# A change to a kernel

A Trainium2 kernel in raw Bass. Each change is traced through the code before it is run; then its result is given, and at the end why.

## The inputs

From the reference program:

~~~python
D_MODEL = 1024
BATCH = 1
SEQ = 256
DEPTH = 1
CHUNK = 64
Q_BLOCK = 128
DSA_HEADS = 8
DSA_HEAD_DIM = D_MODEL // DSA_HEADS
IDX_HEADS = 8
IDX_DIM = 64
IDX_TOPK_MAX = 256
GLA_HEADS = 4
GLA_DK = D_MODEL // 2 // GLA_HEADS
GLA_DV = D_MODEL // GLA_HEADS
GATE_RANK = 16
GATE_TAU = 16.0
N_EXPERTS = 32
TOP_K = 4
D_FF = D_MODEL
SWIGLU_LIMIT = 7.0
SWIGLU_ALPHA = 1.702
EXPERT_BLOCK = 128
EPS = 1e-6
IN_SIZES = (DSA_HEADS * DSA_HEAD_DIM, DSA_HEADS * DSA_HEAD_DIM, DSA_HEADS * DSA_HEAD_DIM,
            IDX_HEADS * IDX_DIM, IDX_DIM, IDX_HEADS,
            GLA_HEADS * GLA_DK, GLA_HEADS * GLA_DK, GLA_HEADS * GLA_DV, GLA_HEADS * GLA_DV,
            GATE_RANK, D_MODEL, D_MODEL)
IN_WIDTH = sum(IN_SIZES)
kernel_name = 'hybrid_dsa_gla_moe_adaln_block'
_drawn_inputs = setup_inputs
def setup_inputs(seed: int = 0) -> dict:
    key = jax.random.key(seed)
    ks = jax.random.split(key, 24)
    D = D_MODEL
    def nrm(k, shape, scale):
        return jax.random.normal(k, shape, jnp.float32) * scale
    return {
        'x': nrm(ks[0], (BATCH, SEQ, D), 1.0),
        'c': nrm(ks[1], (BATCH, D), 1.0),
        'w_ada': nrm(ks[2], (DEPTH, D, 6 * D), D ** -0.5),
        'b_ada': nrm(ks[3], (DEPTH, 6 * D), 0.02),
        'norm1_g': 1.0 + nrm(ks[4], (DEPTH, D), 0.02),
        'w_in': nrm(ks[5], (DEPTH, D, IN_WIDTH), D ** -0.5),
        'w_gate_lr': nrm(ks[6], (DEPTH, GATE_RANK, GLA_HEADS * GLA_DK), GATE_RANK ** -0.5),
        'b_gate': nrm(ks[7], (DEPTH, GLA_HEADS * GLA_DK), 0.1),
        'gla_norm_g': 1.0 + nrm(ks[8], (DEPTH, GLA_DV), 0.02),
        'w_branch_a': nrm(ks[9], (DEPTH, DSA_HEADS * DSA_HEAD_DIM, D), (DSA_HEADS * DSA_HEAD_DIM) ** -0.5),
        'w_branch_b': nrm(ks[10], (DEPTH, GLA_HEADS * GLA_DV, D), (GLA_HEADS * GLA_DV) ** -0.5),
        'w_out': nrm(ks[11], (DEPTH, D, D), D ** -0.5),
        'norm2_g': 1.0 + nrm(ks[12], (DEPTH, D), 0.02),
        'router_w': nrm(ks[13], (DEPTH, D, N_EXPERTS), D ** -0.5),
        'router_b': nrm(ks[14], (DEPTH, N_EXPERTS), 0.01),
        'w_gate_up': nrm(ks[15], (DEPTH, N_EXPERTS, D, 2 * D_FF), D ** -0.5),
        'b_gate_up': nrm(ks[16], (DEPTH, N_EXPERTS, 2 * D_FF), 0.02),
        'w_down': nrm(ks[17], (DEPTH, N_EXPERTS, D_FF, D), D_FF ** -0.5),
        'b_down': nrm(ks[18], (DEPTH, N_EXPERTS, D), 0.02),
        'final_g': 1.0 + nrm(ks[19], (D,), 0.02),
    }
def setup_inputs(seed=0):
    import zlib
    import numpy as np
    out = dict(_drawn_inputs(seed))
    spreads = {}
    factors = {'gla_norm_g': 3.889,
     'b_gate_up': 6.732,
     'b_down': 8.0,
     'final_g': 7.897,
     'router_b': 3.764}
    for name, (base, spread) in spreads.items():
        noise = np.random.default_rng([zlib.crc32(name.encode()), seed]).standard_normal(out[name].shape)
        drawn = base * np.exp(spread * noise) if base else spread * noise
        out[name] = __import__('jax').numpy.asarray(drawn.astype(out[name].dtype))
    for name, factor in factors.items():
        out[name] = (out[name] * factor).astype(out[name].dtype)
    return out
~~~

## The kernel

This version passes the check below. Parts that the changes do not touch are left out, as marked.

~~~python
import itertools
import math
from contextlib import ExitStack
import concourse.bass as bass
from concourse import mybir
F32 = mybir.dt.float32
I32 = mybir.dt.int32
BF16 = mybir.dt.bfloat16
ALU = mybir.AluOpType
ACT = mybir.ActivationFunctionType
AX = mybir.AxisListType
ds = bass.ds
P = 128
CHUNK = 64
EPS = 1e-6
IDX_DIM = 64
GATE_TAU = 16.0
TOP_K = 4
# ... lines 19 to 23 left out
PAD = -2.0e38
SLOTS = 64
PLAN = (
# ... lines 27 to 44 left out
NUMBER = {name: n for n, (name, _) in enumerate(PLAN)}
# ... lines 46 to 59 left out
def hybrid_block(nc, x, c, w_ada, b_ada, norm1_g, w_in, w_gate_lr, b_gate, gla_norm_g, w_branch_a, w_branch_b, w_out,
                 norm2_g, router_w, router_b, w_gate_up, b_gate_up, w_down, b_down, final_g, out):
    _, T, D = x.shape
    TT, KT = T // P, D // P
# ... lines 64 to 66 left out
    DV = D // GH
    NCH = T // CHUNK
    RANK = w_gate_lr.shape[1]
    E = w_gate_up.shape[1]
# ... lines 71 to 84 left out
    with ExitStack() as ctx:
        KB = 1024
        base = 16512
        def sb(name, at_kb, shape, dt=F32):
            return nc.alloc_sbuf_tensor_at(name, shape, dt, offset=base + int(at_kb * KB))
        def sem(name):
            return ctx.enter_context(nc.semaphore(name))
# ... lines 92 to 102 left out
        S = [None, sb("S1", 72, [P, GH * DV]), sb("S2", 84, [P, GH * DV]), sb("S3", 92, [P, GH * DV])]
# ... lines 104 to 112 left out
        h2 = sb("h2", 112, [P, TT, D])
# ... lines 114 to 121 left out
        yb = sb("yb", 144, [P, TT, D])
        bgu = sb("bgu", 144, [3 * E, 2 * D])
        xn = sb("xn", 152, [P, TT, D])
        rel = [sb(f"rel{i}", 152 + 2 * i, [P, 512]) for i in range(2)]
# ... lines 126 to 132 stand in the diff
        prob = [sb(f"prob{i}", 168 + 2 * i, [P, 512]) for i in range(4)]
        probT = [sb(f"probT{i}", 176 + 2 * i, [P, 512]) for i in range(4)]
        gt1 = sb("gt1", 168, [P, D])
        sc2g = sb("sc2g", 172, [P, D])
        sh2 = sb("sh2", 176, [P, D])
# ... lines 138 to 144 left out
        fgb = sb("fgb", 190, [P, D])
        ident = sb("ident", 194, [P, P])
        ones = sb("ones", 194.5, [P, P])
        before = sb("before", 195, [P, P])
# ... lines 149 to 181 left out
        rs = small("rs", [P, 8])
        rt_a = small("rt_a", [P, 8])
        rt_b = small("rt_b", [P, 8])
        lg = sb("lg", 184, [P, TT, E + TOP_K])
# ... lines 186 to 188 left out
        chosen = sb("chosen", 189, [P, TT, 3, E])
# ... lines 190 to 192 left out
        slot_id = sb("slot_id", 186.25, [P, TT, E])
        blocks = sb("blocks", 186.5, [P, E])
        blk_t = sb("blk_t", 186.75, [P, E])
# ... lines 196 to 202 stand in the diff
        cb = small("cb", [P, E])
        first_used = small("first_used", [1, 1], I32)
        table = small("table", [1, 2 * (MAXB + 1) + 2 * E + 1], I32)
# ... lines 206 to 209 left out
        place_of = small("place_of", [3 * E, E])
        key_row = sb("key_row", 187, [P, E])
        ranks = sb("ranks", 188, [P, TT, E])
        dump = sb("dump", 188.75, [3 * E, E])
        over_col = sb("over_col", 187.25, [3 * E, T // SLOTS])
        by_rank = sb("by_rank", 149.25, [E, E])
        blocks_w = sb("blocks_w", 132, [E, 3 * E])
# ... lines 217 to 219 left out
        blocks_col, key_col, rank_col, place_col, place16, first_col, first1, end_col = (
# ... lines 221 to 230 left out
        part = [sb(f"part{i}", at, [P, TT, D], BF16) for i, at in enumerate((120, 124, 190))]
        left = [sb("left0", 132, [P, D]), sb("left1", 138, [P, D])]
        slot_no = sb("slot_no", 146.5, [P, SLOTS])
        weighed = sb("weighed", 140, [P, D])
        zrow = sb("zrow", 148.25, [1, 512], BF16)
# ... lines 236 to 240 left out
        actT = sb("actT", 140, [P, 4, P])
        ysb = sb("ysb", 142, [P, 512])
        sel = sb("sel", 144, [P, TT, SLOTS])
# ... lines 244 to 251 stand in the diff
        ident16 = small("ident16", [P, P], BF16)
        selwT = sb("selwT", 145.5, [P, T])
        wT = sb("wT", 147, [P, P])
        esel = sb("esel", 148, [3 * E, SLOTS], BF16)
# ... lines 256 to 259 left out
        bank = [ctx.enter_context(nc.psum_tensor(f"bank{i}", [P, 512], F32)) for i in range(8)]
        sum_bank = [[bank[6], bank[7]], [bank[0], bank[1]]]
        gu_bank = [bank[4], bank[3]]
        x_bank, a_bank = bank[2], bank[5]
        tile_full = sem("tile_full")
        out_act = sem("out_act")
        out_dve = sem("out_dve")
# ... lines 267 to 269 left out
        g2_in, fg_in, brow_in = sem("g2_in"), sem("fg_in"), sem("brow_in")
        modq_ready = sem("modq_ready")
        pool_step, dve_step, act_step = sem("pool_step"), sem("dve_step"), sem("act_step")
        consts_ready = sem("consts_ready")
        gain1_ready = sem("gain1_ready")
        csig_ready, silc_ready, xss_ready, xvar_ready, xroot_ready, xn_ready = (
            sem(n) for n in ("csig_ready", "silc_ready", "xss_ready", "xvar_ready", "xroot_ready", "xn_ready"))
        softp_ready, gsum_ready, gexp_ready, gdiff_ready, gdec_ready, kd_ready = (
            sem(n) for n in ("softp_ready", "gsum_ready", "gexp_ready", "gdiff_ready", "gdec_ready", "kd_ready"))
        rel_used, at_masked, s_ready = sem("rel_used"), sem("at_masked"), sem("s_ready")
        nmx_ready, exp_ready, prob_ready, gsig_ready = sem("nmx_ready"), sem("exp_ready"), sem("prob_ready"), sem("gsig_ready")
        oss_ready, ovar_ready, oroot_ready, yb_ready = (sem(n) for n in ("oss_ready", "ovar_ready", "oroot_ready", "yb_ready"))
        merged_ready, x2_ready, x2ss_ready, x2var_ready, x2root_ready, h2_ready = (
            sem(n) for n in ("merged_ready", "x2_ready", "x2ss_ready", "x2var_ready", "x2root_ready", "h2_ready"))
        ranks_ready, places_ready, wt_full, wt_out = (sem(n) for n in ("ranks_ready", "places_ready", "wt_full", "wt_out"))
        rneg_ready, rexp_ready, chosen_ready, wts_ready, tables_ready = (
            sem(n) for n in ("rneg_ready", "rexp_ready", "chosen_ready", "wts_ready", "tables_ready"))
        unit_landed = [sem(f"unit_landed{n}") for n in range(6)]
        gu_in = [sem(f"gu_in{j}") for j in range(8)]
# ... lines 289 to 296 stand in the diff
        part_ready = [sem(f"part{i}_ready") for i in range(3)]
        left_ready, gate_ready, esel_ready, wpart_ready, scaled_act, scaled_dve = (
            sem(n) for n in ("left_ready", "gate_ready", "esel_ready", "wpart_ready", "scaled_act", "scaled_dve"))
        sel_ready, gath_full, gx_out, gxT_full, xg_out = (
            sem(n) for n in ("sel_ready", "gath_full", "gx_out", "gxT_full", "xg_out"))
        selw_ready, selwT_full, selw_out = sem("selw_ready"), sem("selwT_full"), sem("selw_out")
        gu_full, gcl_ready, ucl_ready, sig_ready, gs_ready, act_ready = (
            sem(n) for n in ("gu_full", "gcl_ready", "ucl_ready", "sig_ready", "gs_ready", "act_ready"))
        actT_full, actT_out, y_full, y_out, sc_full = (
            sem(n) for n in ("actT_full", "actT_out", "y_full", "y_out", "sc_full"))
        numbers_ready, zrow_ready = sem("numbers_ready"), sem("zrow_ready")
        ident16_ready, ypart_ready = sem("ident16_ready"), [sem(f"ypart{i}_ready") for i in range(3)]
        yrest_ready = [sem(f"yrest{i}_ready") for i in range(3)]
        iota_ready, add_done, last_full = sem("iota_ready"), sem("add_done"), sem("last_full")
# ... lines 311 to 317 stand in the diff
            if name.startswith("sum"):
                eng.wait_ge(modq_ready, int(name[3:]) + 1)
            else:
                wait_tile(eng, name)
        def wait_out(eng, name):
            eng.wait_ge(out_act if TAKER[name] == "A" else out_dve, OUT_COUNT[name])
        class Steps:
# ... lines 325 to 331 left out
            def settle(self):
                self.eng.wait_ge(*self.last)
        block = ctx.enter_context(nc.Block())
        @block.sync
        def _(sp):
            def load_expert_piece(e, j):
                if j < 8:
                    w = w_gate_up[0, e, (j // 2) * 2 * P:(j // 2 + 1) * 2 * P, :].rearrange("(p r) n -> p r n", r=2)
                    sp.dma_start(gu_slot[j][:], w[:, j % 2, :]).then_inc(gu_in[j], 16)
                else:
                    i = j - 8
                    w = w_down[0, e, (i // 2) * 4 * P:(i // 2 + 1) * 4 * P, :].rearrange("(p r) n -> p r n", r=4)
                    sp.dma_start(dn_slot[i][:], w[:, 2 * (i % 2):2 * (i % 2) + 2, :]).then_inc(dn_in[i], 16)
            def land(e, n):
                w, rows, r = ((w_gate_up, slice(n * 2 * P, (n + 1) * 2 * P), 2) if n < 4 else
                              (w_down, slice((n - 4) * 4 * P, (n - 3) * 4 * P), 4))
                src = w[0, e, rows, :] if isinstance(e, int) else w[0, ds(e, 1), rows, :].rearrange("a p n -> (a p) n")
                sp.dma_start(landing[n % 3][:].rearrange("p a n -> p (a n)"),
                             src.rearrange("(p r) n -> p (r n)", r=r)).then_inc(unit_landed[n], 16)
            for n, (kind, i, last) in enumerate(PIECES):
                if n >= NP2:
                    wait_read(sp, PIECES[n - NP2][2])
                sp.dma_start(piece[n % NP2][:], piece_source(kind, i)).then_inc(piece_in[n % NP2], 16)
                if n == 3:
                    sp.dma_start(wsm[:, :, 0:96], columns(w_in, col["ki"], 96)).then_inc(wsm_in, 16)
                    sp.dma_start(wsm[:, :, 96:P], columns(w_in, col["lr"], 32)).then_inc(wsm_in, 16)
                if n == 4:
                    for i in range(2):
                        sp.dma_start(wgl[64 * i:64 * i + RANK, :], w_gate_lr[0, :, 2 * i * P:2 * (i + 1) * P]).then_inc(wgl_in, 16)
                if n == 7:
# ... lines 362 to 368 stand in the diff
            for q in (3, 0, 1, 2):
# ... lines 370 to 379 stand in the diff
                return sp.value_load(table_x[0:1, place:place + 1] if isinstance(place, int) else table_x[0:1, ds(place, 1)], min_val=0, max_val=E - 1)
            sp.wait_ge(gath_full, 1)
            sp.wait_ge(left_ready, TT)
            land(E - 1, 2)
            for n in range(3, 6):
                sp.wait_ge(second_unit_in_place[n - 3], 32)
                land(E - 1, n)
            sp.wait_ge(tables_ready, 1)
            def land_first_half(place):
                expert = expert_at(sp.snap(place + 1))
                for n in range(3):
                    sp.wait_ge(second_unit_in_place[n + 3], 16 * place + 16)
# ... lines 392 to 413 left out
            for t, q in ((0, 0), (1, 0), (1, 1)):
                cols_ = slice(512 * q, 512 * q + 512)
# ... lines 416 to 419 left out
        def _(pool):
# ... lines 421 to 445 left out
                                             pattern=[[0, 2 * GH], [1, CHUNK]], channel_multiplier=-1), at_masked)
            wait_tile(pool, "ya3")
            pool.dma_start(sc2g[:], norm2_g[0:1, :].to_broadcast([P, D])).then_inc(g2_in, 16)
# ... lines 449 to 456 stand in the diff
            for i in range(4):
                q = i // 2
                pool.dma_start(bd[E * i:E * (i + 1), :], b_down[0, :, 512 * q:512 * q + 512]).then_inc(bd_in, 16)
            wait_out(pool, "ab3")
            pool.dma_start(shift_store[:], sh2[0:1, :]).then_inc(shift_out, 16)
            pool.wait_ge(shift_out, 16)
            pool.dma_start(shc[:], shift_store[0].rearrange("(k p) -> p k", p=P), allow_slow_non_contiguous=True).then_inc(shc_in, 16)
# ... lines 464 to 495 left out
            step.settle()
            step(nc.gpsimd.tensor_tensor(bd[:], bd[:], gt2q[:], ALU.mult), gate_ready)
# ... lines 498 to 503 stand in the diff
            for i in range(2):
                step.settle()
                step(nc.gpsimd.tensor_tensor(wrest[:], wrest[:] if i else wts[:], wparts[:, i, :, :], ALU.subtract))
                step.settle()
# ... lines 508 to 515 left out
            pool.wait_ge(first_count_ready, 1)
# ... lines 517 to 522 left out
        def _(act):
# ... lines 524 to 587 left out
            step(A(decay[:].rearrange("p h n -> p (h n)"), gsum[:].rearrange("p h n -> p (h n)"), ACT.Exp,
                   scale=1.0 / GATE_TAU), gdec_ready)
# ... lines 590 to 615 left out
            def take_ya(i):
                t, half = divmod(i, 2)
# ... lines 618 to 647 left out
            def take_T(dst, kind, i):
                t, half = divmod(i, 2)
                take(f"{kind}{i}", (dst[:, 4 * half:4 * half + 4, t * P:(t + 1) * P],
                                    tile(f"{kind}{i}")[:].rearrange("p (h q) -> p h q", h=4), ACT.Copy, {}))
# ... lines 652 to 666 left out
            def norm_root(t):
                act.wait_ge(x2var_ready, t + 1)
                step(A(root[:, t:t + 1], sqe[:, t:t + 1], ACT.Sqrt), x2root_ready)
            def take_partial(t):
                take(f"rp{t}", (rpart[:, t * P:(t + 1) * P], tile(f"rp{t}")[:, 0:P], ACT.Copy, {}))
            def round_part(i, t):
# ... lines 673 to 679 stand in the diff
            norm_root(0)
            round_part(0, 0)
# ... lines 682 to 694 stand in the diff
                step(A(eexp[:, t, :], lg[:, t, 0:E], ACT.Exp, bias=nr8[:, t:t + 1]), rexp_ready)
            round_part(0, 1)
            act.wait_ge(gath_full, 1)
            step(A(gx[:], x_bank[:], ACT.Copy), gx_out)
# ... lines 699 to 702 left out
            A(wT[:], x_bank[:, 0:P], ACT.Copy).then_inc(wt_out, 1)
            act.wait_ge(tables_ready, 1)
            act.wait_ge(part_ready[2], TT)
            nb = act.value_load(table_n, min_val=E, max_val=MAXB)
            def act_block(g1_, g2_):
                act.wait_ge(gu_full, g1_)
                A(sig[:], gu_bank[0][:], ACT.Sigmoid, scale=ALPHA).then_inc(sig_ready, 1)
# ... lines 710 to 737 left out
            for q in range(2):
                cols_ = slice(512 * q, 512 * q + 512)
# ... lines 740 to 743 left out
        def _(dve):
            V = nc.vector
            step = Steps(dve, dve_step)
            def chain(ins, signal=None):
                step(ins, signal)
                step.settle()
            def inverse_root(n, count, seen, var_ready, root_ready, first=0, done=None):
                c_ = slice(first, first + n)
                dve.wait_ge(*seen)
                chain(V.tensor_scalar(sqe[:, c_], sq[:, c_], 1.0 / count, EPS, ALU.mult, ALU.add), var_ready)
                dve.wait_ge(root_ready, 1 if n > 1 else first + 1)
                chain(V.reciprocal(rt_a[:, c_], root[:, c_]))
                chain(V.tensor_tensor(rt_b[:, c_], rt_a[:, c_], rt_a[:, c_], ALU.mult))
                chain(V.tensor_tensor(rt_b[:, c_], rt_b[:, c_], sqe[:, c_], ALU.mult))
                chain(V.tensor_scalar(rt_b[:, c_], rt_b[:, c_], -0.5, 1.5, ALU.mult, ALU.add))
                chain(V.tensor_tensor(rs[:, c_], rt_a[:, c_], rt_b[:, c_], ALU.mult), done)
# ... lines 760 to 770 left out
            def take_xT(i):
                t, half = divmod(i, 2)
# ... lines 773 to 831 left out
            def state(*numbers):
                for half, n in itertools.product(range(2), numbers):
# ... lines 834 to 837 left out
                    for j in range(2):
                        h = 2 * half + j
                        src = tile(name)[:, j * DV:(j + 1) * DV]
                        dst = S[n][:, h * DV:(h + 1) * DV]
# ... lines 842 to 850 left out
            def logits(g):
                if g < 2:
                    n, w, t = 4, P, 0
                else:
                    n, w, t = 2, T, 1
                if g >= 4:
                    wait_tile(dve, f"pt{g - 4}")
                wait_tile(dve, f"lg{g}")
                L = prob[g % 4][:].rearrange("p (h s) -> p h s", h=n)
                chain(V.scalar_tensor_tensor(L, tile(f"lg{g}")[:].rearrange("p (h s) -> p h s", h=n), float(P) ** -0.5,
                                             keep[t][:].unsqueeze(1).to_broadcast([P, n, w]), ALU.mult, ALU.add), out_dve)
                chain(V.tensor_reduce(mx[:, 4 * g:4 * g + n], L, AX.X, ALU.max))
                chain(V.tensor_scalar(nmx[:, 4 * g:4 * g + n], mx[:, 4 * g:4 * g + n], -1.0, None, ALU.mult), nmx_ready)
# ... lines 864 to 870 left out
            def gate(i):
                cc, t = divmod(i, TT)
                dst = yb[:, t, 512 * cc:512 * cc + 512]
                dve.wait_ge(gsig_ready, i + 1)
                chain(V.tensor_tensor(dst, tile(f"gb{i}")[:], dst, ALU.mult), out_dve)
                dst = dst.rearrange("p (h v) -> p h v", h=2)
# ... lines 877 to 895 left out
            for i in range(4):
                t, half = divmod(i, 2)
                for j in range(2):
                    h = 2 * half + j
                    dst = yb[:, t, h * DV:(h + 1) * DV]
# ... lines 901 to 905 left out
            def take_sum(r):
                cols_ = slice(512 * (r % 2), 512 * (r % 2) + 512)
                dst = (gt1, sh2, sc2g)[r // 2][:, cols_]
# ... lines 909 to 922 left out
            def take_wb(i):
                m = mergedT[:, 2 * i:2 * i + 2, :].rearrange("p a b -> p (a b)")
                wait_tile(dve, f"wb{i}")
# ... lines 926 to 928 left out
            def take_wo(i):
# ... lines 930 to 932 left out
                chain(V.tensor_tensor(tmp[:], tile(f"wo{i}")[:], gt1[:, 512 * cc:512 * cc + 512], ALU.mult), out_dve)
                chain(V.tensor_tensor(x2[t][cc][:], xv, tmp[:], ALU.add), x2_ready)
                cols_ = slice(512 * cc, 512 * cc + 512)
                step(V.tensor_tensor(h2[:, t, cols_] if t else u0[:, cols_], x2[t][cc][:], sc2g[:, cols_], ALU.mult), u_ready)
# ... lines 937 to 948 stand in the diff
                dve.wait_ge(piece_in[n % NP2], 16 * (n // NP2 + 1))
                if r >= 2:
                    wait_tile(dve, f"ab{r - 2}")
# ... lines 952 to 989 left out
            take_gate()
            dve.wait_ge(row_full, 1)
# ... lines 992 to 998 stand in the diff
                    step(V.tensor_tensor(part[2][:, t, :], left[t][:], part[1][:, t, :], ALU.subtract), part_ready[2])
                else:
                    chain(V.tensor_tensor(left[t][:], h2[:, t, :], part[0][:, t, :], ALU.subtract), left_ready)
# ... lines 1002 to 1007 left out
            step(V.memset(zrow[:], 0.0), zrow_ready)
            subtract_part(1, 0)
# ... lines 1010 to 1020 stand in the diff
                chain(V.match_replace(lgw[:, t, :], r8[:, t, :], lg[:, t, :], GONE))
                step(V.tensor_scalar(chosen[:, t, :, :], lgw[:, t:t + 1, 0:E].to_broadcast([P, 3, E]), GONE, None, ALU.is_equal),
                     chosen_ready)
            def router_weights(t):
                dve.wait_ge(rexp_ready, t + 1)
                step.settle()
                chain(V.scalar_tensor_tensor(wts[:, t, :], eexp[:, t, :], 1.0, chosen[:, t, 0, :], ALU.mult, ALU.mult,
                                             accum_out=rt_a[:, t:t + 1]))
# ... lines 1029 to 1043 stand in the diff
            step(V.tensor_tensor(over[:], counts.unsqueeze(2).to_broadcast([P, E, T // SLOTS]),
# ... lines 1045 to 1050 stand in the diff
            step(V.tensor_scalar(blocks_w[:], ones[0:E, 0:3 * E], blocks_col[0:E, :], None, ALU.mult))
            chain(V.scalar_tensor_tensor(dump[:], key_row[0:3 * E, :], key_col[:], ones[0:3 * E, 0:E], ALU.is_gt, ALU.mult,
                                         accum_out=rank_col[:]))
            step(V.tensor_scalar(by_rank[:], iota[0:E, 0:E], rank_col[0:E, :], None, ALU.is_equal), ranks_ready)
# ... lines 1055 to 1068 stand in the diff
            step(V.tensor_scalar(first_w[:], ones[0:E, :], first_col[0:E, :], None, ALU.mult))
# ... lines 1070 to 1095 stand in the diff
                dve.wait_ge(gu_full, g1_)
                V.tensor_scalar(gu_bank[1][:], gu_bank[1][:], LIMIT + 1.0, 1.0 - LIMIT, ALU.min, ALU.max).then_inc(ucl_ready, 1)
                dve.wait_ge(sig_ready, g1_)
                V.scalar_tensor_tensor(gcl[:], gu_bank[0][:], LIMIT, sig[:], ALU.min, ALU.mult).then_inc(gs_ready, 1)
                dve.wait_ge(gs_ready, g1_)
                dve.wait_ge(ucl_ready, g1_)
                V.scalar_tensor_tensor(act_t[:], gcl[:], GATE_MOST, gu_bank[1][:], ALU.min, ALU.mult).then_inc(act_ready, 1)
            def scale_y(into, after, signal):
                dve.wait_ge(y_full, after)
                dve.wait_ge(selw_out, after)
                V.scalar_tensor_tensor(into[:], a_bank[:], slot_w[:], gt2q[:], ALU.mult, ALU.mult).then_inc(signal, 1)
            with dve.Fori(0, dve.snap(nb - 1)) as g:
                g1_ = dve.snap(g + 1)
                e = dve.value_load(table_e[0:1, ds(g + 1, 1)], min_val=0, max_val=E - 1)
                dve.wait_ge(gath_full, g1_)
                dve.wait_ge(selw_ready, g1_)
                V.tensor_scalar(slot_no[:], slot_no[:], float(SLOTS), None, ALU.add).then_inc(iota_ready, 1)
                dve.wait_ge(iota_ready, g1_)
                select(e)
# ... lines 1115 to 1121 stand in the diff
                    V.tensor_tensor(a_bank[:], a_bank[:], ypart[i][:], ALU.subtract).then_inc(yrest_ready[i + 1], 1)
            activation(nb)
            scale_y(ysb, dve.snap(nb + 1), y_out)
            dve.wait_ge(gu_in[0], 16 * E)
            for t in range(TT):
                dve.wait_ge(last_full, t + 1)
                for q in range(2):
                    cols_ = slice(512 * q, 512 * q + 512)
# ... lines 1130 to 1132 left out
            for q in range(2):
                cols_ = slice(512 * q, 512 * q + 512)
# ... lines 1135 to 1138 left out
            for q in range(2):
                cols_ = slice(512 * q, 512 * q + 512)
# ... lines 1141 to 1143 left out
        def _(pe):
            M = nc.tensor.matmul
            filled = [0]
            def keep_busy(into, n):
                for _ in range(n):
                    M(into[:], bias3[:, 0:P], bias3[:, 0:512], start=True, stop=True)
            def begin(name):
                assert PLAN[filled[0]][0] == name, (PLAN[filled[0]][0], name)
                if filled[0] >= 8:
                    wait_out(pe, PLAN[filled[0] - 8][0])
                filled[0] += 1
                return tile(name)
            def full(ins):
                ins.then_inc(tile_full, 1)
# ... lines 1158 to 1208 left out
            for i in range(4):
                t, half = divmod(i, 2)
# ... lines 1211 to 1359 left out
            for i in range(4):
                t, half = divmod(i, 2)
# ... lines 1362 to 1394 left out
            for i in range(4):
                t, half = divmod(i, 2)
# ... lines 1397 to 1427 left out
            pe.wait_ge(row_out, 1)
            transposes("hh0", u0, None, 0)
            transposes("hh1", u0, None, 1)
            pe.wait_ge(u_ready, 4)
            transposes("hh3", h2, 1, 1)
            for t in range(TT):
                ps = begin(f"rp{t}")
                for r in range(2):
                    wait_out(pe, f"hh{2 * t + r}")
                    for q in range(4):
                        k = 4 * r + q
                        ins = M(ps[32 * q:32 * q + 32, 0:P], wr[:, k, :], h2T[:, k, t * P:(t + 1) * P], start=(r == 0), stop=(r == 1))
                full(ins)
# ... lines 1441 to 1462 stand in the diff
                            start=(t == 0), stop=(t == TT - 1))
                return ins
            def gather_transposes(into):
                for j in range(4):
# ... lines 1467 to 1488 stand in the diff
                for (a, b), which, rows in zip(zip(ends, ends[1:]), (expert_no, place16, expert_no, first1, blocks_col),
                                               (of_block, of_block, by_place, by_place, ones)):
                    M(ps[0:1, a:b], which[0:E, :], rows[0:E, 0:b - a], start=True, stop=True)
                full(M(ps[:, 256:256 + E], first_w[:], ident[0:E, 0:E], start=True, stop=True))
            def weight_transposes():
                pe.wait_ge(wts_ready, TT)
                nc.tensor.transpose(x_bank[:, 0:P], wts4[:].rearrange("p q t e -> p (q t e)"), ident[:]).then_inc(wt_full, 1)
# ... lines 1496 to 1506 left out
            def bias_rows():
                for i in range(4):
# ... lines 1509 to 1515 stand in the diff
                for k in range(KT):
                    pe.wait_ge(gu_in[k], landed)
                    for u in range(2):
                        for q in range(2):
                            cols_ = slice(1024 * u + 512 * q, 1024 * u + 512 * q + 512)
                            ins = M(gu_bank[u][64 * q:64 * q + 64, :], xg[:, k % 4, 64 * (k // 4):64 * (k // 4) + 64],
                                    gu_slot[k][:, cols_], start=(k == 0), stop=(k == KT - 1))
                    ins.then_inc(gu_used[k] if k < KT - 1 else gu_full, 1)
                    if k == 0:
                        for u in range(2):
# ... lines 1526 to 1532 stand in the diff
                sources = [(t, i) for t in range(TT) for i in range(3)]
                for t, i in sources:
                    for q in range(2):
# ... lines 1536 to 1540 left out
            def down(landed, g1_, g2_):
                pe.wait_ge(ypart_ready[2], g1_)
# ... lines 1543 to 1545 left out
                pe.wait_ge(gs_ready, g1_)
# ... lines 1547 to 1553 left out
                pe.wait_ge(act_ready, g1_)
# ... lines 1555 to 1561 left out
                pe.wait_ge(actT_out, g1_)
                for f in range(KT):
                    if f % 2 == 0:
                        pe.wait_ge(dn_in[f // 2], landed)
                    for q in range(2):
                        ins = M(a_bank[64 * q:64 * q + 64, :], actT[:, f % 4, 64 * (f // 4):64 * (f // 4) + 64],
# ... lines 1568 to 1577 stand in the diff
                pe.wait_ge(part_ready[i], TT)
            wait_out(pe, "te")
            wait_out(pe, "rt")
            pe.wait_ge(wt_out, 1)
            pe.wait_ge(gate_ready, 1)
            with pe.Fori(0, pe.snap(nb - 1)) as g:
                g1_ = pe.snap(g + 1)
                g2_ = pe.snap(g + 2)
                landed = pe.value_load(table_w[0:1, ds(g, 1)], min_val=16, max_val=16 * E)
# ... lines 1587 to 1611 left out
~~~

## The check

Each version is built for the chip and then run in the instruction-level simulator with its race detector on. The run must end, and the outputs must be finite and agree with the reference within bounds. A version can fail by a data race, a semaphore race, a deadlock, NaN or inf, wrong values, a read of memory that it has not written, or a refusal by the build. The simulator fills memory that was never written with NaN and refuses most reads of bytes that still belong to an earlier tile.

## Change 1, to the kernel above

~~~diff
--- before.py
+++ after.py
@@ -126,7 +126,7 @@
         ojunk = sb("ojunk", 166, [P, DV])
         yaT = sb("yaT", 152, [P, H, T])
         ybT = sb("ybT", 160, [P, KT, T])
-        h2T = sb("h2T", 160, [P, KT, T])
+        h2T = sb("h2T", 88, [P, KT, T])
         wgl = sb("wgl", 160, [P, 2 * P])
         wsm = sb("wsm", 162, [P, KT, P])
         lrT = sb("lrT", 167, [P, T])
@@ -196,7 +196,7 @@
         first_slot = small("first_slot", [P, TT])
         steps8 = small("steps8", [P, T // SLOTS])
         over = sb("over", 188.25, [P, E, T // SLOTS])
-        rpart = sb("rpart", 152, [P, T])
+        rpart = sb("rpart", 98, [P, T])
         u0 = sb("u0", 128, [P, D])
         shc = small("shc", [P, KT])
         rb2 = small("rb2", [1, E])
@@ -244,8 +244,8 @@
         chosen2 = sb("chosen2", 144.5, [P, TT, 2, SLOTS], BF16)
         selT = sb("selT", 145, [P, T], BF16)
         ypart = [sb(f"ypart{i}", at, [P, 512], BF16) for i, at in enumerate((142, 143, 145.5))]
-        wpart = sb("wpart", 187, [P, E, TT * 3], BF16)
-        wrest = sb("wrest", 186.5, [P, TT, E])
+        wpart = sb("wpart", 99, [P, E, TT * 3], BF16)
+        wrest = sb("wrest", 99.5, [P, TT, E])
         wtcol = small("wtcol", [P, TT * 3], BF16)
         slot_w = small("slot_w", [P, 1])
         slot_w3 = small("slot_w3", [P, 3])
@@ -289,8 +289,8 @@
         dn_in = [sem(f"dn_in{j}") for j in range(4)]
         bgu_in, bd_in = sem("bgu_in"), sem("bd_in")
         first_count_ready = sem("first_count_ready")
-        u_ready, row_full, row_out, rank0_full, rank1_full, sel0_ready, shift_out, shc_in = (
-            sem(n) for n in ("u_ready", "row_full", "row_out", "rank0_full", "rank1_full", "sel0_ready", "shift_out", "shc_in"))
+        u_ready, row_full, row_out, rank0_full, rank1_full, sel0_ready, shift_out, shc_in, rs1_ready, scaled_ready, added_ready = (
+            sem(n) for n in ("u_ready", "row_full", "row_out", "rank0_full", "rank1_full", "sel0_ready", "shift_out", "shc_in", "rs1_ready", "scaled_ready", "added_ready"))
         gu_used = [sem(f"gu_used{j}") for j in range(8)]
         dn_used = [sem(f"dn_used{j}") for j in range(3)]
         bias3_ready = sem("bias3_ready")
@@ -311,7 +311,7 @@
         fss_ready, fvar_ready, froot_ready, rs_ready, stored = (
             sem(n) for n in ("fss_ready", "fvar_ready", "froot_ready", "rs_ready", "stored"))
         def tile(name):
-            return bank[NUMBER[name] % 8]
+            return bank[5 if name in ("rt", "br") else NUMBER[name] % 8]
         def wait_tile(eng, name):
             eng.wait_ge(tile_full, NUMBER[name] + 1)
         def wait_read(eng, name):
@@ -362,7 +362,7 @@
                     sp.dma_start(gng[:], gla_norm_g[0:1, :].to_broadcast([P, DV])).then_inc(late_in, 16)
                     sp.dma_start(wr[:], router_w[0].rearrange("(k p) n -> p k n", p=P)).then_inc(late_in, 16)
                     sp.dma_start(rb[:], router_b[0:1, :]).then_inc(late_in, 16)
-                if kind in ("wa", "wb"):
+                if kind in ("wa", "wb") and (kind, i) != ("wb", 1):
                     wait_tile(sp, "o3")
                     load_expert_piece(0, 8 + 2 * (kind == "wb") + i)
             last_users = [[last for n, (_, _, last) in enumerate(PIECES) if n % NP2 == q][-1] for q in range(NP2)]
@@ -370,10 +370,14 @@
                 wait_read(sp, last_users[q])
                 load_expert_piece(0, 2 * q)
                 load_expert_piece(0, 2 * q + 1)
+                if q == 3:
+                    wait_tile(sp, "wb3")
+                    land(E - 1, 0)
             second_unit_in_place = [gu_in[1], gu_in[3], gu_in[5], gu_in[7], dn_in[1], dn_in[3]]
-            wait_tile(sp, "rl1")
-            land(E - 1, 0)
-            sp.wait_ge(h2_ready, 4)
+            wait_tile(sp, "rp1")
+            load_expert_piece(0, 11)
+            sp.wait_ge(h2_ready, 2)
+            sp.wait_ge(added_ready, 2)
             sp.wait_ge(gate_ready, 1)
             land(E - 1, 1)
             def expert_at(place):
@@ -449,8 +453,8 @@
             for q in range(2):
                 a = 5 * D + 512 * q
                 pool.dma_start(gt2b[64 * q:64 * q + 64, :], b_ada[0:1, a:a + 512].to_broadcast([64, 512])).then_inc(brow_in, 16)
-            for part, dst in ((2, gt1), (3, sh2), (4, fgb)):
-                pool.dma_start(dst[:], b_ada[0:1, part * D:(part + 1) * D].to_broadcast([P, D])).then_inc(brow_in, 16)
+            for n, dst in ((2, gt1), (3, sh2), (4, fgb)):
+                pool.dma_start(dst[:], b_ada[0:1, n * D:(n + 1) * D].to_broadcast([P, D])).then_inc(brow_in, 16)
             wait_tile(pool, "yT3")
             for i in range(3):
                 pool.dma_start(bgu[E * i:E * (i + 1), :], b_gate_up[0]).then_inc(bgu_in, 16)
@@ -498,6 +502,13 @@
             wait_tile(pool, "wo3")
             for i in range(2):
                 step(nc.gpsimd.memset(ypart[i][:], 0.0), ypart_ready[i])
+            for half in range(2):
+                cols_ = slice(512 * half, 512 * half + 512)
+                pool.wait_ge(scaled_ready, half + 1)
+                nc.gpsimd.tensor_tensor(h2[:, 1, cols_], h2[:, 1, cols_], sh2[:, cols_], ALU.add).then_inc(added_ready, 1)
+            pool.wait_ge(added_ready, 2)
+            pool.wait_ge(part_ready[0], TT)
+            nc.gpsimd.tensor_tensor(left[1][:], h2[:, 1, :], part[0][:, 1, :], ALU.subtract).then_inc(left_ready, 1)
             pool.wait_ge(wts_ready, TT)
             wparts = wpart[:].rearrange("p e (t i) -> p i t e", i=3)
             step(nc.gpsimd.tensor_copy(wparts[:, 0, :, :], wts[:]))
@@ -673,7 +684,7 @@
                 if i:
                     act.wait_ge(left_ready, t + 1)
                 else:
-                    act.wait_ge(h2_ready, 2 * t + 2)
+                    act.wait_ge(added_ready if t else h2_ready, 2)
                 step(A(part[i][:, t, :], left[t][:] if i else h2[:, t, :], ACT.Copy), part_ready[i])
             square_sum(0, 0)
             square_sum(0, 1)
@@ -682,13 +693,17 @@
             square_sum(1, 0)
             round_part(1, 0)
             take_T(h2T, "hh", 2)
+            take_T(h2T, "hh", 0)
             square_sum(1, 1)
-            take_T(h2T, "hh", 0)
+            take_T(h2T, "hh", 1)
             norm_root(1)
-            take_T(h2T, "hh", 1)
             take_T(h2T, "hh", 3)
             take_partial(0)
             take_partial(1)
+            act.wait_ge(rs1_ready, 1)
+            for half in range(2):
+                cols_ = slice(512 * half, 512 * half + 512)
+                A(h2[:, 1, cols_], h2[:, 1, cols_], ACT.Copy, scale=rs[:, 1:2]).then_inc(scaled_ready, 1)
             step(A(warm[:, 1:2], ident[:, 0:1], ACT.Exp))
             for t in range(TT):
                 act.wait_ge(rneg_ready, t + 1)
@@ -937,12 +952,12 @@
             def norm_scale(t):
                 dve.wait_ge(x2ss_ready, 2 * t + 2)
                 chain(V.tensor_tensor(sq[:, t:t + 1], sq[:, t:t + 1], sq[:, TT + t:TT + t + 1], ALU.add))
-                inverse_root(1, D, (x2ss_ready, 2 * t + 2), x2var_ready, x2root_ready, first=t)
-            def norm_rows(t):
+                inverse_root(1, D, (x2ss_ready, 2 * t + 2), x2var_ready, x2root_ready, first=t,
+                             done=rs1_ready if t else None)
+            def first_rows():
                 for half in range(2):
                     cols_ = slice(512 * half, 512 * half + 512)
-                    step(V.scalar_tensor_tensor(h2[:, t, cols_], h2[:, t, cols_] if t else u0[:, cols_], rs[:, t:t + 1],
-                                                sh2[:, cols_], ALU.mult, ALU.add), h2_ready)
+                    step(V.scalar_tensor_tensor(h2[:, 0, cols_], u0[:, cols_], rs[:, 0:1], sh2[:, cols_], ALU.mult, ALU.add), h2_ready)
             def weigh(r):
                 n = PIECE_NO["ada", 4 + r]
                 w, dst = piece[n % NP2], modq[r % 2]
@@ -992,7 +1007,7 @@
             step(V.tensor_copy(cb[:], tile("hc")[:, 64:64 + E]), row_out)
             step.settle()
             norm_scale(0)
-            norm_rows(0)
+            first_rows()
             def subtract_part(i, t):
                 dve.wait_ge(part_ready[i], t + 1)
                 if i:
@@ -1010,11 +1025,12 @@
             dve.wait_ge(numbers_ready, 1)
             step(V.tensor_scalar(esel[:], ones[0:3 * E, 0:SLOTS], expert_no[:], None, ALU.is_gt), esel_ready)
             take_wo(3)
+            step(V.memset(lg[:, :, E:E + TOP_K], PAD))
             norm_scale(1)
-            step(V.memset(lg[:, :, E:E + TOP_K], PAD))
-            for t in range(TT):
+            def logits(t):
                 wait_tile(dve, f"rl{t}")
                 chain(V.scalar_tensor_tensor(lg[:, t, 0:E], tile(f"rl{t}")[:, 0:E], rs[:, t:t + 1], cb[:], ALU.mult, ALU.add), out_dve)
+            def four_largest(t):
                 chain(V.max(r8[:, t, :], lg[:, t, 0:E]))
                 step(V.tensor_scalar(nr8[:, t:t + 1], r8[:, t, 0:1], -1.0, None, ALU.mult), rneg_ready)
                 chain(V.memset(r8[:, t, TOP_K:8], PAD))
@@ -1029,15 +1045,26 @@
                 chain(V.reciprocal(rt_b[:, t:t + 1], rt_a[:, t:t + 1]))
                 chain(V.tensor_scalar(wts[:, t, :], wts[:, t, :], rt_b[:, t:t + 1], None, ALU.mult))
                 step(V.tensor_copy(wts4[:, :, t, :], wts[:, t, :].unsqueeze(1).to_broadcast([P, 2, E])), wts_ready)
+            def chosen_of_slots(*slots):
+                for t, slot in enumerate(slots):
+                    V.tensor_scalar(chosen2[:, t, :, :], slot_no[:].unsqueeze(1).to_broadcast([P, 2, SLOTS]), slot, None, ALU.is_equal)
             def first_slots(t, ranks_):
                 chain(V.scalar_tensor_tensor(first_slot[:, t:t + 1], ranks_, 1.0, chosen[:, t, 0, 0:1], ALU.add, ALU.mult))
                 V.tensor_scalar(sel[:, t, :], slot_no[:], first_slot[:, t:t + 1], None, ALU.is_equal).then_inc(
                     sel_ready if t else sel0_ready, 1)
-            dve.wait_ge(rank0_full, 1)
-            first_slots(0, bank[6][:, 0:1])
-            norm_rows(1)
-            dve.wait_ge(rank1_full, 1)
-            first_slots(1, bank[5][:, 0:1])
+            def choose_slots(t, rank_full, ranks_):
+                dve.wait_ge(rank_full, 1)
+                step.settle()
+                first_slots(t, ranks_)
+            logits(0)
+            four_largest(0)
+            logits(1)
+            choose_slots(0, rank0_full, bank[4][:, 0:1])
+            four_largest(1)
+            choose_slots(1, rank1_full, bank[3][:, 0:1])
+            router_weights(0)
+            router_weights(1)
+            chosen_of_slots(first_slot[:, 0:1], first_slot[:, 1:2])
             wait_tile(dve, "rt")
             counts, counts_col = tile("rt")[:, TT * E:TT * E + E], tile("rt")[0:3 * E, (TT + 1) * E:(TT + 1) * E + 1]
             chain(V.tensor_tensor(over_col[:], counts_col.to_broadcast([3 * E, T // SLOTS]), steps8[0:3 * E, :], ALU.is_gt))
@@ -1045,6 +1072,8 @@
                                  steps8[:].unsqueeze(1).to_broadcast([P, E, T // SLOTS]), ALU.is_gt))
             chain(V.tensor_reduce(blocks_col[:], over_col[:], AX.X, ALU.add))
             chain(V.tensor_reduce(blocks[:], over[:], AX.X, ALU.add))
+            step(V.tensor_scalar(first_used[:], blocks[0:1, 0:1], 1.0, None, ALU.add), first_count_ready)
+            step(V.tensor_copy(ranks[:].rearrange("p t e -> p (t e)"), tile("rt")[:, 0:TT * E]), out_dve)
             step(V.scalar_tensor_tensor(key_col[:], blocks_col[:], sorts_col[:], expert_no[:], ALU.mult, ALU.subtract))
             chain(V.tensor_tensor(key_row[:], blocks[:], sorts_row[:], ALU.mult))
             chain(V.tensor_tensor(key_row[:], key_row[:], iota[:, 0:E], ALU.subtract))
@@ -1055,14 +1084,11 @@
             chain(V.scalar_tensor_tensor(dump[:], iota[0:3 * E, 0:E], rank_col[:], place_of[:], ALU.is_equal, ALU.mult,
                                          accum_out=place_col[:]))
             step(V.tensor_scalar(by_place[:], iota[0:E, 0:E], place_col[0:E, :], None, ALU.is_equal))
-            step(V.tensor_scalar(first_used[:], blocks[0:1, 0:1], 1.0, None, ALU.add), first_count_ready)
             chain(V.tensor_scalar(place16[:], place_col[:], 16.0, 16.0, ALU.mult, ALU.add))
-            step(V.tensor_copy(ranks[:].rearrange("p t e -> p (t e)"), tile("rt")[:, 0:TT * E]), out_dve)
+            subtract_part(1, 1)
             wait_tile(dve, "br")
-            chain(V.scalar_tensor_tensor(dump[:], place_of[:], place_col[:], tile("br")[0:3 * E, 0:E], ALU.is_lt, ALU.mult,
+            chain(V.scalar_tensor_tensor(dump[:], place_of[:], place_col[:], tile("br")[0:3 * E, 4 * E:5 * E], ALU.is_lt, ALU.mult,
                                          accum_out=first_col[:]), out_dve)
-            router_weights(0)
-            router_weights(1)
             step(V.tensor_scalar(started[:], iota[0:3 * E, 0:MAXB + 1], first_col[:], None, ALU.is_ge))
             chain(V.tensor_tensor(end_col[:], first_col[:], blocks_col[:], ALU.add))
             step(V.tensor_scalar(first1[:], first_col[:], 1.0, None, ALU.add))
@@ -1070,26 +1096,20 @@
             step.settle()
             step(V.scalar_tensor_tensor(of_block[:], iota[0:3 * E, 0:MAXB + 1], end_col[:], started[:], ALU.is_lt, ALU.mult),
                  places_ready)
-            subtract_part(0, 1)
             def select(e):
                 for t in range(TT):
                     ins = V.tensor_scalar(pick[:, t, :], slot_no[:], slot_id[:, t, ds(e, 1)], None, ALU.is_equal)
                 ins.then_inc(sel_ready, 1)
-            def select_weights(e):
-                for t in range(TT):
-                    slot = first_slot[:, t:t + 1] if e is None else slot_id[:, t, ds(e, 1)]
-                    V.tensor_scalar(chosen2[:, t, :, :], slot_no[:].unsqueeze(1).to_broadcast([P, 2, SLOTS]), slot, None, ALU.is_equal)
-                one = (wpart[:, 0:1, :] if e is None else wpart[:, ds(e, 1), :]).rearrange("p a b -> p (a b)")
-                V.tensor_copy(wtcol[:], one).then_inc(selw_ready, 1)
+            def weight_of_slots(one):
+                V.tensor_copy(wtcol[:], one.rearrange("p a b -> p (a b)")).then_inc(selw_ready, 1)
             wait_tile(dve, "te")
             chain(V.tensor_copy(table[:], tile("te")[0:1, 0:ends[5]]), tables_ready)
-            subtract_part(1, 1)
             for t in range(TT):
                 chain(V.scalar_tensor_tensor(slot_id[:, t, :], tile("te")[:, 256:256 + E], float(SLOTS), ranks[:, t, :],
                                              ALU.mult, ALU.add), out_dve if t == 1 else None)
                 chain(V.scalar_tensor_tensor(slot_id[:, t, :], slot_id[:, t, :], 1.0, chosen[:, t, 0, :], ALU.add, ALU.mult))
             dve.wait_ge(wpart_ready, 1)
-            select_weights(None)
+            weight_of_slots(wpart[:, 0:1, :])
             dve.wait_ge(gate_ready, 1)
             nb = dve.value_load(table_n, min_val=E, max_val=MAXB)
             def activation(g1_):
@@ -1115,7 +1135,8 @@
                 activation(g1_)
                 dve.wait_ge(selwT_full, g1_)
                 V.tensor_scalar(esel[:], ones[0:3 * E, 0:SLOTS], of_block[:, ds(g + 1, 1)], None, ALU.mult).then_inc(esel_ready, 1)
-                select_weights(e)
+                chosen_of_slots(*(slot_id[:, t, ds(e, 1)] for t in range(TT)))
+                weight_of_slots(wpart[:, ds(e, 1), :])
                 scale_y(a_bank, dve.snap(g + 2), yrest_ready[0])
                 for i in range(2):
                     dve.wait_ge(ypart_ready[i], dve.snap(g + 2))
@@ -1441,22 +1462,6 @@
                 ps = begin(f"rl{t}")
                 wait_out(pe, f"rp{t}")
                 full(M(ps[:, 0:E], rpart[:, t * P:(t + 1) * P], stack[:], start=True, stop=True))
-            ps = begin("rt")
-            keep_busy(ps, 3)
-            pe.wait_ge(chosen_ready, 1)
-            M(bank[6][:, 0:E], before[:], chosen[:, 0, 0, :], start=True, stop=True).then_inc(rank0_full, 1)
-            keep_busy(ps, 2)
-            pe.wait_ge(chosen_ready, 2)
-            M(bank[5][:, 0:E], before[:], chosen[:, 1, 0, :], start=True, stop=False)
-            M(bank[5][:, 0:E], ones[:], chosen[:, 0, 0, :], start=False, stop=True).then_inc(rank1_full, 1)
-            M(ps[:, 0:E], before[:], chosen[:, 0, 0, :], start=True, stop=True)
-            M(ps[:, E:3 * E], ones[:], chosen[:, 0, 0:2, :], start=True, stop=False)
-            M(ps[:, E:2 * E], before[:], chosen[:, 1, 0, :], start=False, stop=False)
-            M(ps[:, 2 * E:3 * E], ones[:], chosen[:, 1, 0, :], start=False, stop=True)
-            for t in range(TT):
-                ins = M(ps[0:3 * E, 3 * E:3 * E + 1], chosen[:, t, :, :].rearrange("p c e -> p (c e)"), ones[:, 0:1],
-                        start=(t == 0), stop=(t == TT - 1))
-            full(ins)
             def gather(into, t):
                 for q in range(2):
                     ins = M(into[64 * q:64 * q + 64, :], sel[:, t, :], h2[:, t, 512 * q:512 * q + 512],
@@ -1467,22 +1472,43 @@
                     ins = nc.tensor.transpose(into[:, j * P:(j + 1) * P],
                                               gx[:].rearrange("p (m i r) -> p m r i", m=2, r=2)[:, j // 2, j % 2, :], ident[:])
                 ins.then_inc(gxT_full, 1)
+            def zero_sums(t, q):
+                M(sum_bank[t][q][:], zrow[0:1, 0:P], zrow[:], start=True, stop=False)
+            pe.wait_ge(zrow_ready, 1)
+            zero_sums(0, 0)
+            zero_sums(0, 1)
+            zero_sums(1, 1)
+            pe.wait_ge(chosen_ready, 1)
+            M(bank[4][:, 0:E], before[:], chosen[:, 0, 0, :], start=True, stop=True).then_inc(rank0_full, 1)
+            wait_out(pe, "rl0")
+            zero_sums(1, 0)
+            M(bank[3][:, 0:E], ones[:], chosen[:, 0, 0, :], start=True, stop=False)
             wait_out(pe, "rl1")
+            pe.wait_ge(h2_ready, 2)
             pe.wait_ge(sel0_ready, 1)
             gather(x_bank, 0)
-            keep_busy(bank[7], 2)
+            pe.wait_ge(chosen_ready, 2)
+            M(bank[3][:, 0:E], before[:], chosen[:, 1, 0, :], start=False, stop=True).then_inc(rank1_full, 1)
+            ps = begin("rt")
+            wait_out(pe, "hh1")
+            M(ps[:, 0:E], before[:], chosen[:, 0, 0, :], start=True, stop=True)
+            M(ps[:, E:3 * E], ones[:], chosen[:, 0, 0:2, :], start=True, stop=False)
+            pe.wait_ge(added_ready, 2)
             pe.wait_ge(sel_ready, 1)
-            pe.wait_ge(h2_ready, 4)
             gather(x_bank, 1).then_inc(gath_full, 1)
-            pe.wait_ge(zrow_ready, 1)
+            M(ps[:, E:2 * E], before[:], chosen[:, 1, 0, :], start=False, stop=False)
+            M(ps[:, 2 * E:3 * E], ones[:], chosen[:, 1, 0, :], start=False, stop=True)
             for t in range(TT):
-                for q in range(2):
-                    M(sum_bank[t][q][:], zrow[0:1, 0:P], zrow[:], start=True, stop=False)
-            ps = begin("br")
-            pe.wait_ge(ranks_ready, 1)
-            full(M(ps[0:3 * E, 0:E], blocks_w[:], by_rank[:], start=True, stop=True))
+                ins = M(ps[0:3 * E, 3 * E:3 * E + 1], chosen[:, t, :, :].rearrange("p c e -> p (c e)"), ones[:, 0:1],
+                        start=(t == 0), stop=(t == TT - 1))
+            full(ins)
             pe.wait_ge(gx_out, 1)
             gather_transposes(x_bank)
+            def rank_blocks():
+                ps = begin("br")
+                pe.wait_ge(ranks_ready, 1)
+                full(M(ps[0:3 * E, 4 * E:5 * E], blocks_w[:], by_rank[:], start=True, stop=True))
+                weight_transposes()
             def block_tables():
                 ps = begin("te")
                 pe.wait_ge(places_ready, 1)
@@ -1509,7 +1535,7 @@
                     q, t = divmod(i, 2)
                     M(sum_bank[t][q][:], wT[E * i:E * (i + 1), :], bd[E * i:E * (i + 1), :], start=False, stop=False,
                       tile_position=(E * i, 0))
-            def gate_up(landed, g1_, beside=()):
+            def gate_up(landed, g1_, beside={}):
                 pe.wait_ge(xg_out, g1_)
                 pe.wait_ge(esel_ready, g1_)
                 pe.wait_ge(selw_out, g1_)
@@ -1526,7 +1552,7 @@
                             for q in range(2):
                                 cols_ = slice(1024 * u + 512 * q, 1024 * u + 512 * q + 512)
                                 M(gu_bank[u][64 * q:64 * q + 64, :], esel[:], bias3[:, cols_], start=False, stop=False)
-                    if k < len(beside):
+                    if k in beside:
                         beside[k]()
             def next_rows(g2_):
                 pe.wait_ge(sel_ready, g2_)
@@ -1568,10 +1594,9 @@
                                 dn_slot[f // 2][:, f % 2, 512 * q:512 * q + 512], start=(f == 0), stop=(f == KT - 1))
                     if f % 2 == 1:
                         ins.then_inc(dn_used[f // 2] if f < KT - 1 else y_full, 1)
-            keep_busy(a_bank, 3)
-            wait_out(pe, "br")
+            keep_busy(gu_bank[0], 3)
             pe.wait_ge(ident16_ready, 1)
-            gate_up(16, 1, (block_tables, weight_transposes))
+            gate_up(16, 1, {0: rank_blocks, 2: block_tables})
             pe.wait_ge(tables_ready, 1)
             nb = pe.value_load(table_n, min_val=E, max_val=MAXB)
             for i in range(3):
~~~

### Trace

1. Hunks in order.
- `h2T` moves 160→88 KiB, `rpart` 152→98, `wpart` 187→99, `wrest` 186.5→99.5.
- New semaphores `rs1_ready`, `scaled_ready`, `added_ready`.
- `tile()` sends "rt" and "br" to `bank[5]`.
- SP: piece (0, 11) is loaded after `rp1`; `land(E - 1, 0)` moves after `wb3`; `h2_ready` 4 becomes `h2_ready` 2 plus `added_ready` 2.
- Pool: the loop variable `part` is renamed `n`; Pool adds `sh2` into `h2[:, 1]` and writes `left[1]`.
- ACT: `round_part` waits on `added_ready` or `h2_ready`; takes are reordered; `h2[:, 1]` is scaled by `rs[:, 1:2]`.
- DVE: `norm_rows` becomes `first_rows`; the router is split into `logits`, `four_largest`, `choose_slots` (banks 4, 3); `router_weights` and `chosen_of_slots` come earlier; `subtract_part(0, 1)` is removed; `subtract_part(1, 1)` precedes "br"; "br" uses columns `4 * E:5 * E`.
- PE: `zero_sums` first; ranks into banks 4 and 3; "rt" interleaved with the gathers; `rank_blocks` and `block_tables` run at k=0 and k=2 of `gate_up`; `keep_busy(gu_bank[0], 3)`; `wait_out(pe, "br")` is removed.

2. SBUF ranges. `h2T` is 8·256·4 = 8 KiB, 88–96. `rpart` is 98–99. `wpart` is 32·6·2 = 384 B from 99, and `wrest` is 256 B from 99.5, so the four are disjoint. `h2T` covers the end of `S2` (84–88 is disjoint) and all of `S3` (92–96), whose readers belong to the GLA phase, before the "hh" transposes on PE. The placements of `landing`, `piece`, `gu_slot` and `dn_slot` are left out, so the landing after `wb3` cannot be checked against them.

3. Semaphore counts. `h2_ready` gets two increments from `first_rows`, and every printed waiter asks 2. `added_ready` gets two from Pool. `left_ready` gets one from DVE (t=0) and one from Pool (t=1). Can the wait for 1 be met by either? Pool's increment follows `part_ready[0]` ≥ 2 from `round_part(0, 1)`, which ACT issues after `round_part(1, 0)` has passed its `left_ready` ≥ 1 wait, so DVE's increment is always the first.

4. The `h2[:, 1]` chain. DVE writes it under `u_ready`. PE reads it in "hh2" and "hh3"; ACT's `take_T(h2T, "hh", 3)` waits on the hh3 tile before the in-place scale. `rs[:, 1:2]` is covered by `act.wait_ge(rs1_ready, 1)`. Pool waits `scaled_ready` per half, then `added_ready` 2 on itself before the subtract. ACT Copy with a pointer scale in SBUF and Pool `tensor_tensor` on SBUF touch no PSUM. `gather(x_bank, 1)` and `land(E - 1, 1)` wait `added_ready` 2.

5. Deadlock? ACT `round_part(0, 1)` needs Pool, which needs only `scaled_ready`, issued earlier on ACT. Pool then needs `part_ready[0]` = 2, which needs `rneg_ready` 2 from `four_largest(1)`. That sits after `choose_slots(0)`, needing `rank0_full`, given after `chosen_ready` 1. `router_weights(1)` needs `rexp_ready` 2, issued before `round_part(0, 1)`. PE `gather(x_bank, 1)` needs `sel_ready` from `choose_slots(1)`, needing `rank1_full`, issued before it. `subtract_part(1, 1)` waits `part_ready[1]` ≥ 2; the ACT line issuing `round_part(1, 1)` is left out. "br" needs `ranks_ready`, signalled before that wait. No cycle appears in the printed lines.

6. Bank numbers. The old code ran `gather(x_bank, 0)` after `wait_out(pe, "rl1")`, and the new one runs `zero_sums(1, 0)` on `bank[0]` after `wait_out(pe, "rl0")`; this fits rp0=6, rp1=7, rl0=0, rl1=1, with hh0..hh3 in banks 2–5 in plan order. PLAN is left out, so this is a fit and not a printed fact. `zero_sums(0, 0)` and `(0, 1)` write banks 6 and 7, drained by `wait_out(pe, f"rp{t}")`. `zero_sums(1, 1)` writes `sum_bank[1][1]` = `bank[1]` with `start=True`.

7. Does that write destroy rl1? `wait_out(pe, "rl1")` comes only later, after `zero_sums(1, 0)`. If rl1 is in `bank[1]`, the matmul `M(sum_bank[1][1][:], zrow..., start=True)` overwrites all 512 columns right after `full(M(ps[:, 0:E], rpart...))`, while DVE reads it in `logits(1)` after `four_largest(0)`. The fit of step 6 needs testing. Old "rt" took bank (rl1+1) and was read while x_bank=2 was gathered, with banks 6 and 5 holding ranks and `keep_busy(bank[7])`; under the fit rt=2 would collide with `gather(x_bank, 0)`, which the passing code ran without waiting on "rt". So step 6 is wrong.

8. Corrected fit. The old wait on "rl1" before writing bank 2 gives rl1=2 or rl0=2. With rl0=0 excluded by consecutiveness unless rl1=1, the options are rl1=2, rl0=1, rp1=0, rp0=7, rt=3, br=4, te=5; or the two are not consecutive in NUMBER. But `begin` asserts plan order, and the loop begins rl0, rl1, then old "rt" consecutively. Old rt avoids 2, 5, 6, 7 (written while it was live) and 0, 1 (zeroed before its read-out): rt is 3 or 4. rt=4 gives rl1=3, rl0=2, br=5, te=6, and te=6 would overwrite a zeroed sum bank, which excludes it. Hence rt=3, rl1=2, rl0=1, rp1=0, rp0=7, br=4, te=5, and hh tiles in 3, 4, 5, 6.

9. With rl0 in `bank[1]`: `zero_sums(1, 1)` writes `bank[1]` before `wait_out(pe, "rl0")`; that wait guards `zero_sums(1, 0)` on `bank[0]`, which held rp1 and was already drained. The only wait between the rl matmuls and `zero_sums(1, 1)` is `pe.wait_ge(zrow_ready, 1)`, signalled by `V.memset(zrow[:], 0.0)` long before `logits(0)`. DVE's read `tile("rl0")[:, 0:E]` waits only on `wait_tile(dve, "rl0")`. PE's write of all of `bank[1]` and DVE's read of it have no semaphore between them. The Trainium skill, "PSUM — Partial Sum Buffer", states that two engines on one bank and quadrant at once collide. This is a data race, and if the write lands first the logits of tile 0 are zero plus `cb`.

10. Remaining places. Bank 5 holds "rt" while "br" writes columns 128:160 after `ranks_ready`, which follows the `ranks` copy on DVE without a settle printed directly on it, though later `chain` calls settle. "te" is also bank 5: `block_tables` waits `places_ready`, after the chained read of "br". Banks 4 and 3 are read in `choose_slots` before `sel_ready`, and `keep_busy(gu_bank[0], 3)` follows the gather waits. The "rt" group stays open across a gather in bank 2, a different bank. `weight_transposes` writes x_bank after `xg_out` and `wts_ready`. `chosen_of_slots` reads `first_slot`, written by chained ops.

11. Weighing. Semaphore counts and the new `h2` chain close. The unordered pair is `zero_sums(1, 1)` on `bank[1]` against `logits(0)` reading rl0; it has no ordering on any schedule and comes before any wrong value reaches an output. Its bank number is derived from the constraints of the passing code rather than from the printed PLAN, which leaves some doubt. The expected first failure is a PSUM data race.

Verdict before the run: it fails with a data race (chance of passing: 14 in 100).

### Result

The version passed the check. It also gave the right result on a Trainium2 chip.

## Why change 1 passed

A near version failed with a data race:

~~~text
PsumBankConflict: PSUM bank conflict (core 0): DVE READ(bank5) and the earlier PE WRITE(bank5) both use PSUM bank 5, partitions 0-31, and nothing orders them: the earlier instruction is PE instruction #941 and engine DVE is only synchronized with PE instructions through #925.
Prior Instruction I-3099 :  PE Matmult wait:S[ranks_ready]>=1 out=[dt.float32@bank5_set+128:[[512, 96], [1, 32]]] in=[dt.float32@by_rank_193_set:[[32, 32], [1, 32]], dt.float32@blocks_w_194_set:[[96, 32], [1, 96]]] start_tensor_calc=True stop_tensor_calc=True tile_size=(32, 128) tile_position=(0, 0)  update:S[tile_full]++1
[cut]
~~~

From that version to this one:

~~~diff
--- before.py
+++ after.py
@@ -1074,4 +1074,5 @@
             chain(V.tensor_reduce(blocks[:], over[:], AX.X, ALU.add))
             step(V.tensor_scalar(first_used[:], blocks[0:1, 0:1], 1.0, None, ALU.add), first_count_ready)
+            step(V.tensor_copy(ranks[:].rearrange("p t e -> p (t e)"), tile("rt")[:, 0:TT * E]), out_dve)
             step(V.scalar_tensor_tensor(key_col[:], blocks_col[:], sorts_col[:], expert_no[:], ALU.mult, ALU.subtract))
             chain(V.tensor_tensor(key_row[:], blocks[:], sorts_row[:], ALU.mult))
@@ -1085,5 +1086,4 @@
             step(V.tensor_scalar(by_place[:], iota[0:E, 0:E], place_col[0:E, :], None, ALU.is_equal))
             chain(V.tensor_scalar(place16[:], place_col[:], 16.0, 16.0, ALU.mult, ALU.add))
-            step(V.tensor_copy(ranks[:].rearrange("p t e -> p (t e)"), tile("rt")[:, 0:TT * E]), out_dve)
             subtract_part(1, 1)
             wait_tile(dve, "br")
~~~

The tightest place is `bank[5]`, now shared by "rt" and "br". PE writes "br" into `ps[0:3 * E, 4 * E:5 * E]` after `pe.wait_ge(ranks_ready, 1)`, so every DVE read of "rt" that stands before `wait_tile(dve, "br")` must precede the `by_rank` instruction that raises `ranks_ready`. The line that keeps this right is `V.tensor_copy(ranks[:]..., tile("rt")[:, 0:TT * E])`, placed ahead of it on DVE, with settled `chain` steps between.

In the near version the copy stands after that signal. The message names I-3099, which waits on `ranks_ready` and writes `bank5_set+128` (4·32) over 96 partitions; the DVE instruction is cut from the message, but the only read of bank 5 between `ranks_ready` and `wait_tile(dve, "br")` is that copy, of columns 0:64, and it is the one line that differs. The columns are disjoint, yet the rule, from the message and from the Trainium skill, "PSUM — Partial Sum Buffer", is that two engines need ordering per bank and quadrant, not per address. The original kernel had the copy late too, but `NUMBER[name] % 8` gave "rt" and "br" different banks. The near version on a chip: not run.

The early `zero_sums` hold as well. The tile order is rp0, rl0, rp1, rl1, likely in banks 7, 0, 1, 2. `wait_out(pe, f"rp{t}")` frees 7 and 1, the wait on hh3 frees 6, and `wait_out(pe, "rl0")` guards bank 0.

The trace in hindsight. Step 8 went wrong: "the loop begins rl0, rl1, then old "rt" consecutively", giving "rl0=1, rp1=0". It assumed a separate loop for the rl tiles. The printed `ps = begin(f"rl{t}")` follows `full(ins)` at the same indentation inside the `for t in range(TT)` that begins `rp{t}`, so the order is rp0, rl0, rp1, rl1. With step 8's rl1=2 this gives rp1=1, rl0=0, rp0=7, hh3=6 and hh1=5, which agrees with `wait_out(pe, "hh1")` before "rt" writes bank 5.

So the race of steps 9 and 11 does not exist: `zero_sums(1, 1)` overwrites rp1, already drained, and `wait_out(pe, "rl0")` guards the right bank. That this wait appeared to guard nothing was the sign of a bad map.

Step 6 used the same wrong order; bank 6 held hh3. In step 2, `h2T` (88–96) does not overlap `S2` (84–88). Step 10 closed the real risk, briefly but correctly.

To carry over. When PSUM banks are handed out by tile number, take the order from the `begin` calls and their loop nesting, and test the map against every printed `wait_out` before calling a race. When two tiles are moved into one bank and quadrant, check that each read of the first precedes the signal that releases the write of the second or, where the columns are disjoint, comes after a wait for that write; disjoint columns alone do not order them.
